# A change to a kernel

A Trainium2 kernel in raw Bass. Each change is traced through the code before it is run; then its result is given, and at the end why.

## The inputs

From the reference program:

~~~python
D_MODEL = 1024
BATCH = 1
SEQ = 512
DEPTH = 1
MIX_WIDTH = D_MODEL
GMLP_WIDTH = MIX_WIDTH // 2
RWKV_WIDTH = MIX_WIDTH - GMLP_WIDTH
HEAD_DIM = 64
GMLP_HEADS = GMLP_WIDTH // HEAD_DIM
RWKV_HEADS = RWKV_WIDTH // HEAD_DIM
CHUNK = 128
DECAY_LORA = 32
ICLR_LORA = 32
GATE_LORA = 96
RWKV_PROJ = 3 * RWKV_WIDTH + DECAY_LORA + ICLR_LORA + GATE_LORA
IN_WIDTH = 2 * GMLP_WIDTH + RWKV_PROJ
N_GROUPS = 4
EXPERTS_PER_GROUP = 8
N_EXPERTS = N_GROUPS * EXPERTS_PER_GROUP
TOP_K = 2
EXPERT_HIDDEN = 512
MOE_BLOCK = 128
RMS_EPS = 1e-6
LN_EPS = 1e-5
GN_EPS = 64e-5
DEPTH_2 = 2
PLE_DIM = 256
N_EVEN = (DEPTH_2 + 1) // 2
N_ODD = DEPTH_2 // 2
SSD_HEADS = 16
SSD_HEAD_DIM = 64
SSD_INNER = SSD_HEADS * SSD_HEAD_DIM
SSD_GROUPS = 2
SSD_HPG = SSD_HEADS // SSD_GROUPS
SSD_STATE = 128
SSD_CONV = 4
SSD_CHUNK = 128
SSD_XBC = SSD_INNER + 2 * SSD_GROUPS * SSD_STATE
SC_DIM = 1024
SC_CONV = 3
MIX_IN = SSD_INNER + SSD_XBC + SSD_HEADS + 3 * SC_DIM
MIX_OUT = SSD_INNER + SC_DIM
def setup_inputs(seed=0):
    out = dict(first_inputs(seed))
    for name, value in second_inputs(seed + 1).items():
        if name != "x":
            out[name + "_2"] = value
    return out
def setup_inputs(seed=0):
    import zlib
    import numpy as np
    out = dict(_drawn_inputs(seed))
    spreads = {}
    factors = {'ada_b': 4.974,
     'norm1_g': 3.462,
     'gmlp_ln_w': 7.621,
     'gmlp_ln_b': 29.05,
     'gmlp_bs': 3.46,
     'rwkv_w2': 6.962,
     'rwkv_a0': 2.727,
     'rwkv_k_k': 26.138,
     'rwkv_k_a': 5.449,
     'rwkv_gn_w': 27.071,
     'rwkv_gn_b': 46.335,
     'norm2_g': 3.524,
     'router_group_b': 8.0,
     'router_expert_b': 22.628,
     'ssd_conv_b_2': 8.0,
     'ssd_d_2': 4.399,
     'ssd_norm_w_2': 29.595,
     'b_qkv_2': 8.0,
     'attn_sinks_2': 8.0,
     'b_o_2': 5.052,
     'b_ple_gate_2': 8.0}
    for name, (base, spread) in spreads.items():
        noise = np.random.default_rng([zlib.crc32(name.encode()), seed]).standard_normal(out[name].shape)
        drawn = base * np.exp(spread * noise) if base else spread * noise
        out[name] = jnp.asarray(drawn.astype(out[name].dtype))
    for name, factor in factors.items():
        out[name] = (out[name] * factor).astype(out[name].dtype)
    return out
~~~

## The kernel

This version passes the check below. Parts that the changes do not touch are left out, as marked.

~~~python
from contextlib import ExitStack
import numpy as np
import concourse.bass as bass
from concourse import mybir
ALU = mybir.AluOpType
ACT = mybir.ActivationFunctionType
AX = mybir.AxisListType
F32 = mybir.dt.float32
I32 = mybir.dt.int32
F32R = mybir.dt.float32r
P = 128
SEQ = 512
D = 1024
KT = D // P
NCH = SEQ // P
HD = 64
LEVELS = 7
RAW = 4
RING = 8
UNIT = 2048
N_EXP = 32
# ... lines 22 to 44 left out
def every(v):
    v = np.asarray(v).reshape(-1)
    return np.broadcast_to(v, (P, v.size))
# ... lines 48 to 55 stand in the diff
    ("final_g", 8, lambda a: chan(a["final_norm_g"])),
] + [(n, -(-(hi - lo) // P), lambda a, lo=lo, hi=hi: chan(a["rwkv_mu"][0][lo:hi])) for n, lo, hi in MU] + [
# ... lines 58 to 82 left out
N_PAR = _n
# ... lines 84 to 88 left out
def gm2(a):
    out = np.zeros((P, 4, 512), np.float32)
    bs = np.asarray(a["gmlp_bs"][0])
    for j in range(4):
# ... lines 93 to 99 stand in the diff
    out = np.empty((N_EXP, 6, P, UNIT), np.float32)
    for n, key in enumerate(("moe_w_gate", "moe_w_up", "moe_w_down")):
        w = np.asarray(a[key][0])
# ... lines 103 to 116 left out
    for name, lo in (("zu", 0), ("r", 1024), ("k", 1536), ("v", 2048)):
# ... lines 118 to 162 left out
PLAN, N_FIRST = dense_plan()
MOE_UNITS = 6 * N_EXP
SPLIT_UNITS = [i for i, p in enumerate(PLAN) if p[0][0] not in ("ada",)]
SPLIT_NO = {i: n for n, i in enumerate(SPLIT_UNITS)}
# ... lines 167 to 172 left out
def aux_plan():
# ... lines 174 to 177 left out
    for c in range(NCH):
# ... lines 179 to 190 left out
                    a += [("mo", c, lv // 2 - 1)]
# ... lines 192 to 198 stand in the diff
    a += [("stt", c, g) for c in range(3) for g in range(2)]
# ... lines 200 to 234 left out
        self.eng, self.sem, self.n = eng, sem, 0
# ... lines 236 to 241 left out
def build(nc, x_t, params, w_dense, p_t, w_moe, out_t, stop=None):
    ctx = ExitStack()
    with ctx:
# ... lines 245 to 249 left out
        sem = Named(nc, ctx)
        ring = sb("ring", RING * UNIT)
        ring_r = nc.alloc_sbuf_tensor_at("ring_r", [P, 4 * UNIT], F32R, offset=SBUF_AT + RAW * UNIT * 4)
        par = sb("par", N_PAR)
        masks = sb("masks", 12 * P)
        reset = sb("reset", SEQ)
        mod = sb("mod", 48)
        gain = sb("gain", 64)
# ... lines 258 to 260 left out
        psD = ctx.enter_context(nc.psum_tensor("psD", [P, 2, 2, 512], F32))
        psA = ctx.enter_context(nc.psum_tensor("psA", [P, 4, 512], F32))
        ident, ones, blk = (masks[:, P * i:P * i + P] for i in range(3))
# ... lines 264 to 267 left out
        def pc(name, j=None, n=1):
            lo, w = PCOL[name]
            return par[:, lo:lo + w] if j is None else par[:, lo + j:lo + j + n]
        def flat(lo, n):
            return arena[:, lo:lo + n]
        def area(lo, tiles):
            return arena[:, lo:lo + tiles * SEQ].rearrange("p (k t) -> p k t", k=tiles)
        X, H, YC = area(0, 8), area(4096, 8), area(8192, 8)
# ... lines 276 to 278 left out
        RF, KF, VF, KKF, AF, CF, EF = (flat(o + 2048 * i, 2048) for i in range(7))
        LO = area(o + 14336, 3)
# ... lines 281 to 286 left out
        small = flat(sp + 4864, 512)
        AR = HF.rearrange("p (j c a t) -> p j c a t", j=4, c=4, a=2)
        def ring_of(u, nk, nco):
            lo = (u % RAW) * UNIT
            return ring[:, lo:lo + nk * nco].rearrange("p (k n) -> p k n", k=nk)
        def bank(name):
            return psA[:, AUX_NO[name] % 4, :]
        def dbank(group):
            return psD[:, GROUP_NO[group] % 2, :, :]
        def ready(eng, name):
            eng.wait_ge(sem("aux_ready"), AUX_NO[name] + 1)
        def freed(name):
            return sem(f"aux_free{AUX_NO[name] % 4}")
        def group_ready(eng, group):
            eng.wait_ge(sem("units_done"), last_unit(("zv",) if group[0] == "zv" else group) + 1)
        def group_freed(group):
            return sem(f"pair_free{GROUP_NO[group] % 2}")
        def loaded(eng, u):
            eng.wait_ge(sem(f"ring_full{u % RAW}"), 16 * (u // RAW + 1))
        def parts_of(u, nk, nco):
            lo = 2 * (SPLIT_NO[u] % 2) * UNIT
# ... lines 308 to 316 left out
        class Ahead:
# ... lines 318 to 323 left out
            def enter(self, group):
                self(last_unit(("zv",) if group[0] == "zv" else group) + 1)
            def leave(self, group):
                self(last_unit(("zv",) if group[0] == "zv" else group) + 2)
        def part_ready(eng, name, k):
            eng.wait_ge(sem("x_lo"), PART_NO[(name, k)] + 1)
        def part_hi_ready(eng, name, k):
# ... lines 331 to 337 stand in the diff
        MROW0, MROW = flat(sp, 2048), small
        H_P = parts(o + 3 * 2048, o + 5 * 2048, 8)
# ... lines 340 to 347 left out
        pair_rows = nc.dram_tensor("pair_rows", (2 * SEQ, D), F32, kind="Internal").ap()
# ... lines 349 to 354 left out
        MB = 8192
# ... lines 356 to 358 left out
        def take_small(n, *shape):
            lo = at[0]
# ... lines 361 to 367 left out
        LG, GD, GE, GV, OHG = (take_small(n, 4, n // 4) for n in (144, 16, 16, 16, 16))
        GM, GP, GS, M1, M2, E2, W1, W2, T4 = (take_small(4, 4, 1) for _ in range(9))
# ... lines 370 to 380 left out
        XO = flat(MB + 8704, 1024)
        SG, HB, HO = (flat(MB + 10752 + 512 * i, 512) for i in range(3))
        XEP = [area_r(MB + 8704 + 1024 * i, 2) for i in range(2)]
# ... lines 384 to 390 stand in the diff
        CUT0 = RAW
        gate_bank, up_bank, y_banks = psD[:, 0, 0, :], psD[:, 0, 1, :], psD[:, 1, :, :]
# ... lines 393 to 415 left out
        def expert_unit(e, j, tile):
# ... lines 417 to 423 stand in the diff
                sp_.wait_ge(sem("m_lo"), E.unit(j) + 1)
                dst, src = expert_unit(slice(e, e + 1), unit, slot_tile(slot))
                sp_.dma_start(dst, src).then_inc(sem(f"m_full{slot}"), 16)
            def body(E):
                sp_.wait_ge(sem("x_in"), 16)
                for j, unit in stage_units(E):
                    load(E, j, E.e if unit < 4 else E.e - 1, unit)
            for e in range(N_EXP):
# ... lines 432 to 448 stand in the diff
                                           bounds_check=SEQ - 1, oob_is_err=False)
        def scatter(pool, e, buf):
            return pool.indirect_dma_start(pair_rows, bass.IndirectOffsetOnAxis(ap=pair_i[:, e:e + 1], axis=0),
# ... lines 452 to 496 left out
        def moe_act(act, step, root, ahead, x_hi):
            for k in range(KT):
                act.wait_ge(sem("x_mixed"), k + 1)
                act.activation(YC[:, k, :], X[:, k, :], ACT.Square).then_inc(sem("sq2"), 1)
            root(small[:, :])
            for k in range(KT):
# ... lines 503 to 514 stand in the diff
                    act.activation(HT[:, m, 512 * h:512 * h + 512], bank(n_), ACT.Copy).then_inc(freed(n_), 1)
                    act.wait_ge(freed(n_), AUX_NO[n_] // 4 + 1)
                act.dma_start(token_rows[P * m:P * m + P, :], HT[:, m, :]).then_inc(sem("rows_out"), 16)
            def m_cut(E, j):
                slot = E.place(j, RAW)
                act.wait_ge(sem(f"m_full{slot}"), 16 * (E.unit(j) // RAW + 1))
                if E.unit(j) >= PARTS:
                    act.wait_ge(sem("m_used"), E.unit(j) + 1 - PARTS)
                act.activation(expert_parts(E.place(j, PARTS))[0], slot_tile(slot), ACT.Copy).then_inc(sem("m_hi"), 1)
# ... lines 524 to 530 left out
                act.wait_ge(sem("m_used"), E.unit(3) + 1)
# ... lines 532 to 541 left out
                act.wait_ge(sem("m_used"), E.unit(1) + 1 if not first else 2)
# ... lines 543 to 554 left out
            act.wait_ge(sem("units_done"), N_FIRST)
# ... lines 556 to 558 left out
            x_copy(Expert(0), 0)
# ... lines 560 to 565 stand in the diff
            for b in range(2):
                act.wait_ge(sem(f"y_stored{b}"), 16 * (N_EXP // 2 + 1))
            n_over = act.value_load(over_i[0:1, 7:8], min_val=0, max_val=MAX_OVER)
            with act.If(n_over > 0):
                with act.Fori(0, MAX_OVER) as b:
                    act.wait_ge(sem("o_xt"), b + 1)
                    act.activation(XO, x_banks, ACT.Copy).then_inc(sem("o_xe"), 1)
                    act.wait_ge(sem("o_gu"), b + 1)
                    act.activation(SG, gate_bank, ACT.Silu).then_inc(sem("o_sg"), 1)
                    act.wait_ge(sem("o_y"), b + 1)
                    act.activation(YS[0], y_banks, ACT.Copy).then_inc(sem("o_ys"), 1)
# ... lines 577 to 590 stand in the diff
        def moe_vector(dve, step, take, inv_sqrt, ahead, x_lo):
# ... lines 592 to 595 left out
            take(("ss", 2), dve.tensor_scalar(small[:, :], bank(("ss", 2)), 1.0 / D, 1e-6, ALU.mult, ALU.add))
# ... lines 597 to 605 left out
            def top(values, top_v, diff, weight, onehot, n):
                step(dve.tensor_reduce(top_v, values, AX.X, ALU.max))
                step(dve.tensor_tensor(diff, values, top_v.to_broadcast([P, 4, n]), ALU.subtract))
                step(dve.scalar_tensor_tensor(weight, diff, 0.0, bc(DESC[:, 0:n], [P, 4, n], 1),
                                              ALU.is_equal, ALU.mult))
# ... lines 611 to 618 stand in the diff
            step(dve.tensor_tensor(TMP, le, bc(OHG, [P, 4, 8, 4], 2), ALU.mult))
            step(dve.tensor_reduce(SEL, TMP, AX.X, ALU.add))
# ... lines 621 to 628 stand in the diff
            step(dve.tensor_tensor(W2, W1, E2, ALU.mult))
# ... lines 630 to 681 left out
            def body(E):
# ... lines 683 to 693 left out
                dve.wait_ge(sem("m_used"), E.unit(5) + 1)
# ... lines 695 to 697 left out
                dve.tensor_tensor(HB, SG, up_bank, ALU.mult).then_inc(sem("h_done"), 1)
# ... lines 699 to 702 left out
            x_rest(Expert(0), 0)
# ... lines 704 to 709 stand in the diff
                with dve.Fori(0, MAX_OVER) as b:
                    dve.wait_ge(sem("o_sg"), b + 1)
                    dve.tensor_tensor(HB, SG, up_bank, ALU.mult).then_inc(sem("o_h"), 1)
# ... lines 713 to 730 stand in the diff
                                             ALU.mult, ALU.mult).then_inc(sem("x_final"), 1)
                if k >= 1:
                    x_lo("x0", k - 1, X0_P, X[:, k - 1, :])
# ... lines 734 to 740 stand in the diff
            rw = pc("router_w").rearrange("p (k e) -> p k e", k=KT)
# ... lines 742 to 769 left out
            def gate_up(bank_, xe, tiles):
                for i, t in enumerate(tiles):
                    w = t.rearrange("p (k n) -> p k n", k=4)
                    for k in range(4):
                        kk_ = 4 * i + k
                        mm = pe.matmul(bank_, xe[:, P * kk_:P * kk_ + P], w[:, k, :], start=(kk_ == 0), stop=(kk_ == 7))
                    yield mm
            def down(tiles):
                for i, t in enumerate(tiles):
                    w = t.rearrange("p (k n) -> p k n", k=2)
                    for h in range(2):
                        for k in range(2):
                            kk_ = 2 * i + k
                            mm = pe.matmul(y_banks[:, h, :], HO[:, P * kk_:P * kk_ + P],
                                           w[:, k, 512 * h:512 * h + 512], start=(kk_ == 0), stop=(kk_ == 3))
                    yield mm
# ... lines 786 to 802 left out
                mm.then_inc(sem("m_used"), 1)
# ... lines 804 to 823 left out
                    mm.then_inc(sem("m_used"), 1)
# ... lines 825 to 851 left out
            with pe.If(n_over > 0):
                with pe.Fori(0, MAX_OVER) as b:
# ... lines 854 to 882 stand in the diff
        DT = [flat(21504 + 512 * i, 512) for i in range(8)]
        SELH = flat(21504, 2048).rearrange("p (h t) -> p h t", h=16)
        GB = [flat(25600 + 512 * i, 512) for i in range(4)]
# ... lines 886 to 931 left out
        def second_act(act, step, root, ahead, x_hi):
# ... lines 933 to 940 left out
            for q in range(12):
# ... lines 942 to 945 left out
                dst = YS2[:, q, :] if q < 8 else BC[:, q - 8, :]
                act.activation(dst, dbank(g)[:, b, :], ACT.Identity, scale=pc("conv_w", 36 + q),
                               bias=pc("conv_b", q)).then_inc(sem("conv_a"), 1)
                act.wait_ge(sem("conv_b"), q + 1)
                act.activation(dst, dst, ACT.Silu).then_inc(sem("xbc_done"), 1)
                if b == 1:
                    ahead.leave(g)
# ... lines 953 to 959 stand in the diff
                act.activation(BTOK[:, c].rearrange("p g n -> p (g n)"), bank(n_)[:, 0:256], ACT.Copy)\
                   .then_inc(freed(n_), 1)
            act.wait_ge(sem("last_in"), 1)
            act.activation(DEE, DEE, ACT.Exp).then_inc(sem("last_exp"), 1)
            act.activation(DEC, DEC, ACT.Exp).then_inc(sem("last_exp"), 1)
# ... lines 965 to 1102 left out
        def second_vector(dve, step, take, inv_sqrt, ahead, x_lo):
# ... lines 1104 to 1129 left out
            for q in range(12):
                g, b = ("xbc", q // 2), q % 2
                dst = YS2[:, q, :] if q < 8 else BC[:, q - 8, :]
# ... lines 1133 to 1150 left out
            dve.wait_ge(sem("dt_exp"), 1)
# ... lines 1152 to 1157 left out
                step(dve.scalar_tensor_tensor(q_, q_, 1.0 / n, s2, ALU.add, ALU.mult))
# ... lines 1159 to 1165 stand in the diff
            step(dve.tensor_copy(SELH[0:16], ident[0:16, 0:16].unsqueeze(2).to_broadcast([16, 16, P])))
# ... lines 1167 to 1415 left out
        def second_tensor(pe, aux, filled, dense, colsum, weights, product, tile_of):
# ... lines 1417 to 1465 left out
            for j in range(8):
# ... lines 1467 to 1472 left out
                for o_ in range(2):
                    h = 2 * j + o_
                    for c in range(4):
                        cs = slice(P * c, P * c + P)
                        dst = out[HD * o_:HD * o_ + HD, cs]
# ... lines 1478 to 1576 left out
        def _(sp_):
            sp_.dma_start(XF, x_t).then_inc(sem("x_in"), 16)
            sp_.dma_start(par[:, :], params).then_inc(sem("par_in"), 16)
            def load(i):
# ... lines 1581 to 1586 left out
                lo = (i % RAW) * UNIT
                sp_.dma_start(ring[:, lo:lo + nk * nco], w_dense[i, :, 0:nk * nco])\
                   .then_inc(sem(f"ring_full{i % RAW}"), 16)
            for i in range(N_FIRST):
                load(i)
                if PLAN[i][0] == ("lora_g",):
                    for n, g in ((1, "lora_wa"), (0, "lora_g")):
                        at = g1_at if n == 0 else g2_at
                        sp_.wait_ge(sem("units_done"), last_unit((g,)) + 1)
# ... lines 1596 to 1605 stand in the diff
        @block.gpsimd
# ... lines 1607 to 1649 left out
        def _(act):
            step = Steps(act, sem("act_step"))
            roots = [0]
            def root(ap):
                roots[0] += 1
                act.wait_ge(sem("root_in"), roots[0])
                act.activation(ap, ap, ACT.Sqrt).then_inc(sem("root_out"), 1)
# ... lines 1657 to 1702 left out
            for name, buf in (("r", R), ("k", K), ("v", V)):
                for h in range(2):
                    ahead.enter((name, h))
                    group_ready(act, (name, h))
                    for b in range(2):
                        j = 2 * h + b
                        act.activation(buf[:, j, :], dbank((name, h))[:, b, :], ACT.Identity,
# ... lines 1710 to 1726 stand in the diff
                act.activation(C[:, j, :], bank(("wl", j)), ACT.Sigmoid, bias=pc("w0", j))\
                   .then_inc(freed(("wl", j)), 1)
            for j in range(4):
                ready(act, ("al", j))
                act.activation(A[:, j, :], bank(("al", j)), ACT.Sigmoid, bias=pc("a0", j))\
                   .then_inc(freed(("al", j)), 1)
            act.wait_ge(sem("kk_raw"), 1)
            act.activation(EF, KKF, ACT.Square).then_inc(sem("kk_sq"), 1)
            for j in range(4):
# ... lines 1736 to 1750 stand in the diff
                    if c > 0:
                        ready(act, ("st", c - 1))
                    act.activation(buf, bank((nm, c)), ACT.Copy).then_inc(freed((nm, c)), 1)
                for lv in range(LEVELS):
                    for q in range(2):
                        ready(act, ("u", c, lv, q))
                        act.activation(UI[:, 512 * q:512 * q + 512], bank(("u", c, lv, q)), ACT.Copy)\
                           .then_inc(freed(("u", c, lv, q)), 1)
# ... lines 1759 to 1764 left out
                act.activation(UU, bank(("u0", c)), ACT.Copy).then_inc(freed(("u0", c)), 1)
                ready(act, ("sa", c))
                act.activation(SAS, bank(("sa", c)), ACT.Copy).then_inc(freed(("sa", c)), 1)
                ready(act, ("y", c))
                act.activation(V[:, :, P * c:P * c + P],
                               bank(("y", c)).rearrange("p (j t) -> p j t", j=4), ACT.Copy)\
                   .then_inc(freed(("y", c)), 1)
            for j in range(4):
                act.wait_ge(sem("gn_c"), j + 1)
# ... lines 1774 to 1781 stand in the diff
                x_hi(YC_P[0][:, k, :], YC[:, k, :])
            ahead(N_FIRST - 1)
# ... lines 1784 to 1790 left out
        def _(dve):
            step = Steps(dve, sem("dve_step"))
            asked = [0]
            def inv_sqrt(ins, ap):
                asked[0] += 1
                ins.then_inc(sem("root_in"), 1)
                dve.wait_ge(sem("root_out"), asked[0])
                step(dve.reciprocal(ap, ap))
# ... lines 1799 to 1805 left out
            def take(name, ins):
                ins.then_inc(freed(name), 1)
                dve.wait_ge(freed(name), AUX_NO[name] // 4 + 1)
            def cut(n):
# ... lines 1810 to 1813 left out
                dve.tensor_tensor(lo_, ring_of(u, nk, nco), hi, ALU.subtract).then_inc(sem("w_lo"), 1)
            ahead = Ahead(cut)
            ahead.limit = last_unit(("lora_g",))
            def x_lo(name, k, both, src):
                part_hi_ready(dve, name, k)
# ... lines 1819 to 1825 stand in the diff
            take(("ss", 1), dve.tensor_scalar(small[:, :], bank(("ss", 1)), 1.0 / D, 1e-6, ALU.mult, ALU.add))
            inv_sqrt(dve.nop(), small[:, :])
            for k in range(KT):
                ins = dve.tensor_tensor(H[:, k, :], X[:, k, :], small[:, :], ALU.mult)
            step(ins)
            ready(dve, ("mod",))
            take(("mod",), dve.tensor_tensor(mod[:, 0:16], bank(("mod",))[:, 0:16], pc("ada_b", 0, 16), ALU.add))
# ... lines 1833 to 1852 left out
            for name, buf in (("r", R), ("k", K), ("v", V)):
                for h in range(2):
                    ahead.enter((name, h))
                    for b in range(2):
                        j = 2 * h + b
                        dve.wait_ge(sem("shift_a"), n + 1)
                        ins = dve.scalar_tensor_tensor(
                            buf[:, j, 1:SEQ], dbank((name, h))[:, b, 0:SEQ - 1], pc("mu_r", n),
                            buf[:, j, 1:SEQ], ALU.mult, ALU.add)
                        ins.then_inc(sem("shift_b"), 1)
                        n += 1
# ... lines 1864 to 1880 stand in the diff
            step(ins)
            dve.nop().then_inc(sem("kk_raw"), 1)
            for j in range(4):
                dve.wait_ge(freed(("al", j)), AUX_NO[("al", j)] // 4 + 1)
# ... lines 1885 to 1915 left out
            step(dve.tensor_tensor(cum, cum, half.unsqueeze(2).to_broadcast([P, 16, P]), ALU.subtract))
# ... lines 1917 to 1923 stand in the diff
            def cv(t, j):
                return t[:, j, :].rearrange("p (c t) -> p c t", c=4)
# ... lines 1926 to 1936 stand in the diff
            dve.wait_ge(sem("bk"), 8)
            dve.wait_ge(sem("ar"), 8)
            for c in range(4):
                n_ = ("gm", c)
                ready(dve, n_)
                bs = G2[:, 0, :].rearrange("p (j t) -> p j t", j=4)
# ... lines 1943 to 1949 stand in the diff
                        pass
# ... lines 1951 to 1969 left out
                for lv in range(LEVELS):
# ... lines 1971 to 1993 left out
                    if lv in (2, 4):
                        n_ = ("mo", c, lv // 2 - 1)
                        ready(dve, n_)
                        lo = 16 + 8 * c + 4 * (lv // 2 - 1)
# ... lines 1998 to 2027 left out
            for j in range(4):
                inverse(counts_[j], NB[:, j, :])
                step(dve.tensor_tensor(E[:, j, :], E[:, j, :], NB[:, j, :], ALU.mult))
                step(dve.tensor_scalar(E[:, j, :], E[:, j, :], pc("gn_w", j), pc("gn_b", j), ALU.mult, ALU.add))
                step(dve.tensor_tensor(YC[:, 4 + j, :], YC[:, 4 + j, :], E[:, j, :], ALU.add))
            for j in range(4):
# ... lines 2034 to 2040 stand in the diff
                x_lo("yc", k, YC_P, YC[:, k, :])
            for h in range(4):
                ahead.enter(("w_out", h))
                group_ready(dve, ("w_out", h))
                for b in range(2):
                    j = 2 * h + b
                    dve.scalar_tensor_tensor(X[:, j, :], dbank(("w_out", h))[:, b, :], mod[:, 16 + j:17 + j],
                                             X[:, j, :], ALU.mult, ALU.add).then_inc(sem("x_mixed"), 1)
# ... lines 2049 to 2058 left out
        def _(pe):
            done_aux = [0]
            def aux(name):
                n = done_aux[0]
                assert AUX[n] == name, (AUX[n], name)
                done_aux[0] += 1
                if n >= 4:
                    pe.wait_ge(sem(f"aux_free{n % 4}"), n // 4)
                return psA[:, n % 4, :]
            def filled(mm):
                mm.then_inc(sem("aux_ready"), 1)
# ... lines 2070 to 2072 left out
            def product(out, w, x, start, stop_):
# ... lines 2074 to 2077 left out
            def keep_clock(bank_, n):
                for _ in range(n):
                    pe.matmul(bank_, ones, masks[:, 0:SEQ], start=True, stop=True)
            def dense(group, rhs, widths=(P, P), at=None, order=lambda k: k):
                n = GROUP_NO[group]
                if n >= 2:
                    pe.wait_ge(sem(f"pair_free{n % 2}"), n // 2)
                keep_clock(psD[:, n % 2, 0, :], WARM.get(at, 0))
                units = UNITS_OF[group]
                k0, total = 0, sum(nk for _, nk, _ in units)
                for u, nk, nco in units:
                    w = weights(u, nk, nco)
                    offs = [sum(widths[:b]) for b in range(len(widths))]
                    def column(b, k):
                        off, width = offs[b], widths[b]
                        return product(psD[0:width, n % 2, b, :], [v[:, k, off:off + width] for v in w],
                                       rhs(order(k0 + k)), k0 + k == 0, k0 + k == total - 1)
                    if at is not None:
                        for k in range(nk):
                            part_ready(pe, at, order(k0 + k))
                            for b in range(len(widths)):
                                mm = column(b, k)
                    else:
                        for b in range(len(widths)):
                            for k in range(nk):
                                mm = column(b, k)
                    mm.then_inc(sem("units_done"), 1)
                    k0 += nk
            def tile_of(both):
                return lambda k: (both[0][:, k, :], both[1][:, k, :])
            def colsum(name, src, tiles, m=ones, ready_at=None):
                out = aux(name)
                for k in range(tiles):
                    if ready_at is not None:
                        pe.wait_ge(sem(ready_at[0]), ready_at[1](k))
                    mm = pe.matmul(out, m, src(k), start=(k == 0), stop=(k == tiles - 1))
                filled(mm)
# ... lines 2115 to 2150 left out
            hr = tile_of(H_P)
# ... lines 2152 to 2158 stand in the diff
            pe.wait_ge(sem("lora_w"), 1)
# ... lines 2160 to 2166 stand in the diff
            for j in range(4):
# ... lines 2168 to 2270 left out
            pe.wait_ge(sem("lora_g"), 1)
# ... lines 2272 to 2274 left out
            for h in range(4):
# ... lines 2276 to 2282 stand in the diff
STOP = None
def kernel(**inputs):
# ... lines 2285 to 2287 left out
    dense = np.zeros((len(PLAN) + 2, P, UNIT), np.float32)
# ... lines 2289 to 2306 left out
~~~

## The check

Each version is built for the chip and then run in the instruction-level simulator with its race detector on. The run must end, and the outputs must be finite and agree with the reference within bounds. A version can fail by a data race, a semaphore race, a deadlock, NaN or inf, wrong values, a read of memory that it has not written, or a refusal by the build. The simulator fills memory that was never written with NaN and refuses most reads of bytes that still belong to an earlier tile.

## Change 1, to the kernel above

~~~diff
--- before.py
+++ after.py
@@ -48,8 +48,8 @@
 def rows(w, k0, nk, cols):
     w = np.asarray(w)[k0 * P:(k0 + nk) * P][:, cols]
     return w.reshape(nk, P, -1).transpose(1, 0, 2)
-MU = [("mu_r", 0, 512), ("mu_k", 512, 1024), ("mu_v", 1024, 1536), ("mu_xw", 1536, 1568),
-      ("mu_xa", 1568, 1600), ("mu_xg", 1600, 1696)]
+MU = [("mu_r", 0, 512), ("mu_k", 512, 1024), ("mu_v", 1024, 1536), ("mu_xwa", 1536, 1600),
+      ("mu_xg", 1600, 1696)]
 PARAMS = [
     ("c", 8, lambda a: chan(a["c"])), ("ada_b", 48, lambda a: chan(a["ada_b"][0])),
     ("norm1_g", 8, lambda a: chan(a["norm1_g"][0])), ("norm2_g", 8, lambda a: chan(a["norm2_g"][0])),
@@ -93,7 +93,7 @@
         for o in range(2):
             out[64 * o:64 * o + 64, 0, P * j:P * j + P] = bs[2 * j + o]
     out[0:32, 1] = np.asarray(a["rwkv_w2"][0])
-    out[0:32, 2] = np.asarray(a["rwkv_a2"][0])
+    out[32:64, 2] = np.asarray(a["rwkv_a2"][0])
     out[0:96, 3] = np.asarray(a["rwkv_g2"][0])
     return out.reshape(P, UNIT)
 def moe_units(a):
@@ -192,7 +192,7 @@
         a += [("u0", c), ("sa", c), ("y", c)] + ([("st", c)] if c < NCH - 1 else [])
     a += [("gnm", j) for j in range(4)] + [("gnv", j) for j in range(4)] + [("gg", j) for j in range(4)]
     a += [("ss", 2), ("lg",)] + [("ht", m, h) for m in range(4) for h in range(2)] + [("rank",), ("idx",)]
-    a += [("comb", k) for k in range(KT)] + [("ss", 3)]
+    a += [("comb", k) for k in range(4)]
     a += [("da_t",), ("last",)]
     a += [("bct", c) for c in range(4)] + [("xst", c, h) for c in range(4) for h in range(2)]
     a += [("cb", g) for g in range(2)]
@@ -331,7 +331,7 @@
             eng.wait_ge(sem("x_hi"), PART_NO[(name, k)] + 1)
         g1_at, g2_at = ((RAW + 2 * (SPLIT_NO[last_unit((g,))] % 2)) * UNIT for g in ("lora_g", "lora_wa"))
         G1, G2 = ring[:, g1_at:g1_at + UNIT], ring[:, g2_at:g2_at + UNIT].rearrange("p (k n) -> p k n", k=4)
-        LORAS = [(("lora_wa",), 0, 32, 0), (("lora_wa",), 1, 32, 1), (("lora_g",), 0, 96, 2)]
+        LORAS = [(("lora_wa",), 64, 0), (("lora_g",), 96, 2)]
         VTMP = flat(sp + 2816, 2048)
         LM = [CF[:, 0:1024], flat(o + 14336, 1024)]
         UI = CF[:, 1024:2048]
@@ -384,7 +384,12 @@
         XEP = [[v, w] for v, w in zip(XEP, (area_r(MB + 22528 + 1024 * i, 2) for i in range(2)))]
         HTP = [area_r(MB + 11776, 1), area_r(MB + 24576, 1)]
         W3 = area_r(MB + 18432, 8)
+        over_w3 = flat(MB + 18432, 2 * UNIT)
         YS = [flat(MB + 12288 + 1024 * i, 1024) for i in range(2)]
+        def comb_bank(n):
+            return bank(("comb", n)) if n < 4 else psD[:, (n - 4) // 2, (n - 4) % 2, :]
+        def comb_at(k, m):
+            return comb_bank(2 * m + k // 4)[:, P * (k % 4):P * (k % 4) + P]
         DIAG = [flat(4096 + P * i, P) for i in range(8)]
         YG = [flat(5120 + 1024 * i, 1024) for i in range(7)] + [flat(MB + 14336, 1024)]
         SQ3 = area(MB + 15360, 8)
@@ -417,7 +422,11 @@
             return tile, w_moe[e, j].rearrange("e p n -> p (e n)")
         def slot_tile(s):
             return ring[:, s * UNIT:(s + 1) * UNIT]
-        def moe_sync(sp_):
+        def over_tile(j):
+            if j % 4 < 2:
+                return slot_tile((N_FIRST + 2 + j % 4) % RAW)
+            return over_w3[:, (j % 4 - 2) * UNIT:(j % 4 - 1) * UNIT]
+        def moe_sync(sp_, load_dense):
             sp_.wait_ge(sem("units_done"), N_FIRST)
             def load(E, j, e, unit):
                 slot = E.place(j, RAW)
@@ -432,17 +441,26 @@
                 body(Expert(e))
             for j, unit in ((2, 4), (3, 5)):
                 load(Expert(N_EXP), j - 2, N_EXP - 1, unit)
-            sp_.wait_ge(sem("m_used"), MOE_UNITS)
             sp_.wait_ge(sem("m_lo"), CUT0 + MOE_UNITS)
+            for i in range(N_FIRST, N_FIRST + 2):
+                load_dense(i)
             sp_.wait_ge(sem("over_ready"), 1)
             n_over = sp_.value_load(over_i[0:1, 7:8], min_val=0, max_val=MAX_OVER)
             with sp_.If(n_over > 0):
+                sp_.wait_ge(sem("m_used"), MOE_UNITS)
                 for b in range(MAX_OVER):
                     ex = sp_.value_load(over_i[0:1, b:b + 1], min_val=0, max_val=N_EXP - 1)
                     for j in range(6):
-                        dst, src = expert_unit(bass.ds(ex, 1), j, slot_tile(j))
+                        if j == 4:
+                            sp_.wait_ge(sem("o_gu"), b + 1)
+                        dst, src = expert_unit(bass.ds(ex, 1), j, over_tile(j))
                         sp_.dma_start(dst, src).then_inc(sem("o_weights"), 16)
                     sp_.wait_ge(sem("o_stored"), (b + 1) * 16)
+            sp_.wait_ge(sem("pairs_out"), 1)
+            for m in range(4):
+                sp_.dma_start(YG[4 + m], pair_rows[P * (4 + m):P * (5 + m), :]).then_inc(sem(f"y_in{m}"), 16)
+            for m in range(4):
+                sp_.wait_ge(sem(f"y_in{m}"), 32)
         def gather(pool, e, buf):
             return pool.indirect_dma_start(buf, None, token_rows,
                                            bass.IndirectOffsetOnAxis(ap=idx[:, e:e + 1], axis=0),
@@ -503,12 +521,12 @@
                 act.wait_ge(sem("xn2"), k + 1)
                 act.activation(H[:, k, :], H[:, k, :], ACT.Identity, bias=mod[:, 24 + k:25 + k])\
                    .then_inc(sem("h2"), 1)
-            act.wait_ge(sem("gd"), 1)
-            act.activation(GE, GD, ACT.Exp).then_inc(sem("ge"), 1)
+            act.wait_ge(sem("logit_diff"), 1)
+            act.activation(GE, GD, ACT.Exp).then_inc(sem("logit_exp"), 1)
             for m in range(4):
                 if m == 2:
-                    act.wait_ge(sem("e2_in"), 1)
-                    act.activation(E2, E2, ACT.Exp).then_inc(sem("e2"), 1)
+                    act.wait_ge(sem("logit_diff"), 2)
+                    act.activation(E2, E2, ACT.Exp).then_inc(sem("logit_exp"), 1)
                 for h in range(2):
                     n_ = ("ht", m, h)
                     ready(act, n_)
@@ -560,6 +578,10 @@
             for e in range(N_EXP):
                 body(Expert(e))
             h_copy(Expert(N_EXP))
+            ahead.limit = len(PLAN)
+            for i in range(2):
+                act.wait_ge(sem("m_used"), MOE_UNITS - 2 + i)
+                ahead(N_FIRST + i)
             act.wait_ge(sem("m_used"), MOE_UNITS)
             act.wait_ge(sem(f"y_stored{(N_EXP - 1) % 2}"), 16 * (N_EXP // 2))
             act.activation(YS[(N_EXP - 1) % 2], y_banks, ACT.Copy).then_inc(sem("y_copied"), 1)
@@ -577,14 +599,17 @@
                     act.wait_ge(sem("o_stored"), (b + 1) * 16)
             act.wait_ge(sem("rows_out"), 16 * 4)
             act.wait_ge(sem("diag"), 1)
-            for n in (0, 4, 1, 5, 2, 6, 3, 7):
-                act.dma_start(YG[n], pair_rows[P * n:P * n + P, :]).then_inc(sem("y_in"), 16)
-            ahead.limit = len(PLAN)
-            ahead(N_FIRST + 1)
-            for k in range(KT):
-                act.wait_ge(sem("x_moe"), k + 1)
-                act.activation(SQ3[:, k, :], X[:, k, :], ACT.Square).then_inc(sem("sq3"), 1)
-            root(small[:, :])
+            act.nop().then_inc(sem("pairs_out"), 1)
+            for m in range(4):
+                act.dma_start(YG[m], pair_rows[P * m:P * m + P, :]).then_inc(sem(f"y_in{m}"), 16)
+            for m in range(4):
+                for k in range(KT):
+                    act.wait_ge(sem("x_moe"), KT * m + k + 1)
+                    act.activation(SQ3[:, k, P * m:P * m + P], X[:, k, P * m:P * m + P], ACT.Square)\
+                       .then_inc(sem("sq3"), 1)
+                if m > 0:
+                    root(small[:, P * (m - 1):P * m])
+            root(small[:, P * 3:P * 4])
             for k in range(KT):
                 act.wait_ge(sem("x_final"), k + 1)
                 x_hi(X0_P[0][:, k, :], X[:, k, :])
@@ -611,8 +636,8 @@
                 step(dve.tensor_reduce(T4, weight, AX.X, ALU.max))
                 step(dve.tensor_tensor(onehot, weight, T4.to_broadcast([P, 4, n]), ALU.is_equal))
             top(LG[:, :, 0:4], GM, GD, GV, OHG, 4)
-            dve.nop().then_inc(sem("gd"), 1)
-            dve.wait_ge(sem("ge"), 1)
+            dve.nop().then_inc(sem("logit_diff"), 1)
+            dve.wait_ge(sem("logit_exp"), 1)
             step(dve.tensor_reduce(GS, GE, AX.X, ALU.add))
             step(dve.reciprocal(GP, GS))
             le = LG[:, :, 4:36].rearrange("p m (g e) -> p m e g", g=4)
@@ -621,8 +646,8 @@
             top(SEL, M1, D1, V8, OH1, 8)
             step(dve.scalar_tensor_tensor(SEL2, OH1, NEG, SEL, ALU.mult, ALU.add))
             top(SEL2, M2, D1, V8, OH2, 8)
-            dve.tensor_tensor(E2, M2, M1, ALU.subtract).then_inc(sem("e2_in"), 1)
-            dve.wait_ge(sem("e2"), 1)
+            dve.tensor_tensor(E2, M2, M1, ALU.subtract).then_inc(sem("logit_diff"), 1)
+            dve.wait_ge(sem("logit_exp"), 2)
             step(dve.tensor_scalar(T4, E2, 1.0, None, ALU.add))
             step(dve.reciprocal(T4, T4))
             step(dve.tensor_tensor(W1, GP, T4, ALU.mult))
@@ -704,6 +729,8 @@
             for e in range(N_EXP):
                 body(Expert(e))
             h_rest(Expert(N_EXP))
+            ahead.limit = len(PLAN)
+            ahead(N_FIRST + 1)
             dve.wait_ge(sem("over_ready"), 1)
             n_over = dve.value_load(over_i[0:1, 7:8], min_val=0, max_val=MAX_OVER)
             with dve.If(n_over > 0):
@@ -713,18 +740,22 @@
                     dve.wait_ge(sem("o_ht"), b + 1)
                     dve.tensor_copy(HO, h_bank).then_inc(sem("o_hte"), 1)
                     dve.wait_ge(sem("o_stored"), (b + 1) * 16)
-            ahead.limit = len(PLAN)
-            ahead(N_FIRST + 1)
-            for k in range(KT):
-                n_ = ("comb", k)
-                ready(dve, n_)
-                dve.scalar_tensor_tensor(X[:, k, :], bank(n_), mod[:, 40 + k:41 + k], X[:, k, :],
-                                         ALU.mult, ALU.add).then_inc(sem("x_moe"), 1)
-                dve.wait_ge(sem("x_moe"), k + 1)
-                dve.nop().then_inc(freed(n_), 1)
-            ready(dve, ("ss", 3))
-            take(("ss", 3), dve.tensor_scalar(small[:, :], bank(("ss", 3)), 1.0 / D, 1e-6, ALU.mult, ALU.add))
-            inv_sqrt(dve.nop(), small[:, :])
+            def mean_root(m):
+                blk_ = slice(P * m, P * m + P)
+                dve.wait_ge(sem("ss3"), m + 1)
+                step(dve.tensor_scalar(small[:, blk_], comb_bank(m)[:, 0:P], 1.0 / D, 1e-6, ALU.mult, ALU.add))
+                inv_sqrt(dve.nop(), small[:, blk_])
+            for m in range(4):
+                for k in range(KT):
+                    dve.wait_ge(sem("combined"), 2 * m + k // 4 + 1)
+                    dve.scalar_tensor_tensor(X[:, k, P * m:P * m + P], comb_at(k, m),
+                                             mod[:, 40 + k:41 + k], X[:, k, P * m:P * m + P],
+                                             ALU.mult, ALU.add).then_inc(sem("x_moe"), 1)
+                if m > 0:
+                    mean_root(m - 1)
+            mean_root(3)
+            for k in range(4):
+                dve.nop().then_inc(freed(("comb", k)), 1)
             for k in range(KT + 1):
                 if k < KT:
                     dve.scalar_tensor_tensor(X[:, k, :], X[:, k, :], pc("final_g", k), small[:, :],
@@ -734,7 +765,7 @@
             if stop == 2:
                 dve.wait_ge(sem("x_final"), KT)
                 dve.nop().then_inc(sem("result"), 1)
-        def moe_tensor(pe, aux, filled, dense, colsum, product):
+        def moe_tensor(pe, aux, filled, dense, colsum, product, keep_clock):
             colsum(("ss", 2), lambda k: YC[:, k, :], KT, ready_at=("sq2", lambda k: k + 1))
             pe.wait_ge(sem("h2"), KT)
             out = aux(("lg",))
@@ -854,29 +885,44 @@
                     pe.wait_ge(sem("o_x"), (b + 1) * 16)
                     x_rows(None, 0, "o_xt")
                     pe.wait_ge(sem("o_xe"), b + 1)
-                    pe.wait_ge(sem("o_weights"), (b + 1) * 96)
-                    for mm in gate_up(gate_bank, XO, [slot_tile(0), slot_tile(1)]):
+                    pe.wait_ge(sem("o_weights"), (b + 1) * 96 - 32)
+                    for mm in gate_up(gate_bank, XO, [over_tile(0), over_tile(1)]):
                         pass
-                    for mm in gate_up(up_bank, XO, [slot_tile(2), slot_tile(3)]):
+                    for mm in gate_up(up_bank, XO, [over_tile(2), over_tile(3)]):
                         pass
                     mm.then_inc(sem("o_gu"), 1)
                     pe.wait_ge(sem("o_h"), b + 1)
                     h_rows("o_ht")
                     pe.wait_ge(sem("o_hte"), b + 1)
-                    for mm in down([slot_tile(4), slot_tile(5)]):
+                    pe.wait_ge(sem("o_weights"), (b + 1) * 96)
+                    for mm in down([over_tile(4), over_tile(5)]):
                         pass
                     mm.then_inc(sem("o_y"), 1)
                     pe.wait_ge(sem("o_stored"), (b + 1) * 16)
             pe.wait_ge(sem("diag"), 1)
-            pe.wait_ge(sem("y_in"), 16 * 8)
-            for k in range(KT):
-                out = aux(("comb", k))
-                for m in range(4):
+            for k in range(4):
+                aux(("comb", k))
+            keep_clock(comb_bank(0), 9)
+            def square_sum(m):
+                blk_ = slice(P * m, P * m + P)
+                pe.wait_ge(sem("x_moe"), KT * (m + 1) if m == 0 else 4 * (m + 1))
+                for k in range(KT):
+                    pe.wait_ge(sem("sq3"), KT * m + k + 1)
+                    mm = pe.matmul(comb_bank(m)[:, 0:P], ones, SQ3[:, k, blk_], start=(k == 0), stop=(k == KT - 1))
+                mm.then_inc(sem("ss3"), 1)
+            for m in range(4):
+                pe.wait_ge(sem(f"y_in{m}"), 32)
+                for k in range(KT):
                     for ch in range(2):
-                        mm = pe.matmul(out[:, P * m:P * m + P], YG[4 * ch + m][:, P * k:P * k + P],
+                        mm = pe.matmul(comb_at(k, m), YG[4 * ch + m][:, P * k:P * k + P],
                                        DIAG[4 * ch + m], start=(ch == 0), stop=(ch == 1))
-                filled(mm)
-            colsum(("ss", 3), lambda k: SQ3[:, k, :], KT, ready_at=("sq3", lambda k: k + 1))
+                    if k % 4 == 3:
+                        mm.then_inc(sem("combined"), 1)
+                if m > 0:
+                    square_sum(m - 1)
+            square_sum(3)
+            for k in range(4):
+                filled(pe.nop())
         YS2, BC = area(4096, 16), area(12288, 4)
         XDT = flat(14336, 4096).rearrange("p (c n) -> p c n", c=4)
         HIN = [flat(18432 + 1024 * c, 1024) for c in range(3)]
@@ -953,7 +999,7 @@
             ahead.leave(("dt",))
             act.wait_ge(sem("dt_abs"), 1)
             act.activation(DT[2][0:16], DT[1][0:16], ACT.Exp, scale=-1.0).then_inc(sem("dt_exp"), 1)
-            act.activation(gain[0:16, 56:57], pc("a_log")[0:16], ACT.Exp).then_inc(sem("a_exp"), 1)
+            act.activation(gain[0:16, 56:57], pc("a_log")[0:16], ACT.Exp).then_inc(sem("dt_exp"), 1)
             for c in range(4):
                 n_ = ("bct", c)
                 ready(act, n_)
@@ -1159,7 +1205,7 @@
             step(dve.scalar_tensor_tensor(q_, q_, 1.0, s_, ALU.add, ALU.mult))
             step(dve.tensor_scalar(x, x, 0.0, None, ALU.max))
             step(dve.scalar_tensor_tensor(q_, q_, 2.0, x, ALU.mult, ALU.add))
-            dve.wait_ge(sem("a_exp"), 1)
+            dve.wait_ge(sem("dt_exp"), 2)
             da, acs = DT[6][0:16], DT[7][0:16]
             step(dve.tensor_scalar(da, q_, gain[0:16, 56:57], -1.0, ALU.mult, ALU.mult))
             step(dve.tensor_tensor_scan(acs, reset[0:16, :], da, 0.0, ALU.mult, ALU.add))
@@ -1596,10 +1642,10 @@
                         sp_.dma_start(ring[:, at:at + UNIT], w_dense[len(PLAN) + n]).then_inc(sem(f"gm{n + 1}_in"), 16)
             if stop == 1:
                 return finish(sp_)
-            moe_sync(sp_)
+            moe_sync(sp_, load)
             if stop == 2:
                 return finish(sp_)
-            for i in range(N_FIRST, len(PLAN)):
+            for i in range(N_FIRST + 2, len(PLAN)):
                 load(i)
             second_sync(sp_)
             finish(sp_)
@@ -1710,17 +1756,16 @@
                                        scale=gain[:, 8 + n:9 + n]).then_inc(sem("shift_a"), 1)
                         n += 1
                     ahead.leave((name, h))
-            for g, b, w, i in LORAS:
-                if b == 0:
-                    ahead.enter(g)
-                    group_ready(act, g)
-                act.activation(LO[0:w, i, :], dbank(g)[0:w, b, :], ACT.Identity,
+            for g, w, i in LORAS:
+                ahead.enter(g)
+                group_ready(act, g)
+                act.activation(LO[0:w, i, :], dbank(g)[0:w, 0, :], ACT.Identity,
                                scale=gain[0:w, 8 + n:9 + n]).then_inc(sem("shift_a"), 1)
                 n += 1
                 ahead.leave(g)
             act.wait_ge(sem("shift_b"), 13)
             act.activation(LO[0:32, 0, :], LO[0:32, 0, :], ACT.Tanh).then_inc(sem("lora_w"), 1)
-            act.wait_ge(sem("shift_b"), 15)
+            act.wait_ge(sem("shift_b"), 14)
             act.activation(LO[0:96, 2, :], LO[0:96, 2, :], ACT.Sigmoid).then_inc(sem("lora_g"), 1)
             for j in range(4):
                 ready(act, ("wl", j))
@@ -1736,15 +1781,15 @@
                 root(NB[:, j, :])
             act.wait_ge(sem("cum"), 1)
             act.activation(gain[:, 32:48], gain[:, 48:64], ACT.Exp).then_inc(sem("chunk_gain"), 1)
-            for k_, name in ((0, "exp_r"), (1, "exp_a"), (2, "exp_b")):
+            for k_ in range(3):
                 act.wait_ge(sem("cum"), k_ + 1)
                 if k_ == 0:
                     ready(act, ("gm", 3))
-                    act.activation(VTMP, EF, ACT.Exp).then_inc(sem(name), 1)
+                    act.activation(VTMP, EF, ACT.Exp).then_inc(sem("decay_exp"), 1)
                 elif k_ == 1:
-                    act.activation(CF, CF, ACT.Exp).then_inc(sem(name), 1)
+                    act.activation(CF, CF, ACT.Exp).then_inc(sem("decay_exp"), 1)
                 else:
-                    act.activation(EF, EF, ACT.Exp, scale=-1.0).then_inc(sem(name), 1)
+                    act.activation(EF, EF, ACT.Exp, scale=-1.0).then_inc(sem("decay_exp"), 1)
             for c in range(NCH):
                 for nm, buf in (("bt", BTK), ("kt", KTK), ("vt", VTK)):
                     ready(act, (nm, c))
@@ -1774,8 +1819,7 @@
                 act.activation(C[:, j, :], E[:, j, :], ACT.Square).then_inc(sem("gn_sq"), 1)
             for j in range(4):
                 root(NB[:, j, :])
-            act.wait_ge(sem("ya"), 1)
-            act.wait_ge(sem("yb"), 1)
+            act.wait_ge(sem("y_halves"), 2)
             ahead.limit = N_FIRST - 1
             ahead(last_unit(("w_out", 0)))
             for k in range(KT):
@@ -1819,7 +1863,7 @@
                 dve.tensor_tensor(both[1][:, k, :], src, both[0][:, k, :], ALU.subtract).then_inc(sem("x_lo"), 1)
             dve.wait_ge(sem("par_in"), 16)
             lo = PCOL["mu_r"][0]
-            dve.tensor_scalar(gain[:, 8:23], par[:, lo:lo + 15], -1.0, 1.0, ALU.mult, ALU.add)\
+            dve.tensor_scalar(gain[:, 8:22], par[:, lo:lo + 14], -1.0, 1.0, ALU.mult, ALU.add)\
                .then_inc(sem("omm"), 1)
             step(dve.tensor_scalar(gain[:, 24:28], pc("k_a"), -1.0, 1.0, ALU.mult, ALU.add))
             ready(dve, ("ss", 1))
@@ -1864,17 +1908,16 @@
                     dve.wait_ge(sem("shift_b"), n)
                     dve.nop().then_inc(group_freed((name, h)), 1)
                     ahead.leave((name, h))
-            for g, b, w, i in LORAS:
+            for g, w, i in LORAS:
                 ahead.enter(g)
                 dve.wait_ge(sem("shift_a"), n + 1)
-                dve.scalar_tensor_tensor(LO[0:w, i, 1:SEQ], dbank(g)[0:w, b, 0:SEQ - 1],
+                dve.scalar_tensor_tensor(LO[0:w, i, 1:SEQ], dbank(g)[0:w, 0, 0:SEQ - 1],
                                          pc("mu_r", n)[0:w], LO[0:w, i, 1:SEQ], ALU.mult, ALU.add)\
                    .then_inc(sem("shift_b"), 1)
                 n += 1
-                if b == 1 or i == 2:
-                    dve.wait_ge(sem("shift_b"), n)
-                    dve.nop().then_inc(group_freed(g), 1)
-                    ahead.leave(g)
+                dve.wait_ge(sem("shift_b"), n)
+                dve.nop().then_inc(group_freed(g), 1)
+                ahead.leave(g)
             dve.wait_ge(sem("gm2_in"), 16)
             for j in range(4):
                 ins = dve.tensor_scalar(KK[:, j, :], K[:, j, :], pc("k_k", j), None, ALU.mult)
@@ -1917,7 +1960,7 @@
             dve.nop().then_inc(sem("cum"), 1)
             step(dve.tensor_tensor(CF, EF, CF, ALU.subtract))
             dve.nop().then_inc(sem("cum"), 1)
-            dve.wait_ge(sem("exp_r"), 1)
+            dve.wait_ge(sem("decay_exp"), 1)
             dve.nop().then_inc(sem("cum"), 1)
             arr = [AR[:, j, :, 1, :] for j in range(4)]
             ara = [AR[:, j, :, 0, :] for j in range(4)]
@@ -1926,11 +1969,11 @@
             vt = VTMP.rearrange("p (k t) -> p k t", k=4)
             for j in range(4):
                 dve.tensor_tensor(arr[j], cv(R, j), cv(vt, j), ALU.mult).then_inc(sem("ar"), 1)
-            dve.wait_ge(sem("exp_a"), 1)
+            dve.wait_ge(sem("decay_exp"), 2)
             for j in range(4):
                 dve.scalar_tensor_tensor(ara[j], cv(KK, j), -1.0, cv(C, j), ALU.mult, ALU.mult)\
                    .then_inc(sem("ar"), 1)
-            dve.wait_ge(sem("exp_b"), 1)
+            dve.wait_ge(sem("decay_exp"), 3)
             for j in range(4):
                 dve.tensor_tensor(A[:, j, :], A[:, j, :], E[:, j, :], ALU.mult).then_inc(sem("bk"), 1)
                 dve.tensor_tensor(K[:, j, :], K[:, j, :], E[:, j, :], ALU.mult).then_inc(sem("bk"), 1)
@@ -1943,7 +1986,7 @@
                 t1 = T1[:, 0, :].rearrange("p (j t) -> p j t", j=4)
                 take(n_, dve.tensor_tensor(t1, bank(n_).rearrange("p (j t) -> p j t", j=4), bs, ALU.add))
                 step(dve.tensor_tensor(YC[:, 0:4, P * c:P * c + P], YC[:, 0:4, P * c:P * c + P], t1, ALU.mult))
-            dve.nop().then_inc(sem("ya"), 1)
+            dve.nop().then_inc(sem("y_halves"), 1)
             for c in range(NCH):
                 for q in range(4):
                     for nm, buf in (("ab", AB), ("ak", AK)):
@@ -2034,7 +2077,7 @@
                 n_ = ("gg", j)
                 ready(dve, n_)
                 take(n_, dve.tensor_tensor(YC[:, 4 + j, :], YC[:, 4 + j, :], bank(n_), ALU.mult))
-            dve.nop().then_inc(sem("yb"), 1)
+            dve.nop().then_inc(sem("y_halves"), 1)
             ahead.limit = N_FIRST - 1
             ahead(last_unit(("w_out", 0)))
             for k in range(KT):
@@ -2152,7 +2195,7 @@
             for name in ("zu", "r", "k", "v"):
                 for h in range(2):
                     dense((name, h), hr)
-            dense(("lora_wa",), hr, (32, 32))
+            dense(("lora_wa",), hr, (64,))
             dense(("lora_g",), hr, (96,))
             g2, ws = G2, G1[:, 0:1024].rearrange("p (h t) -> p h t", h=8)
             pe.wait_ge(sem("gm2_in"), 16)
@@ -2160,7 +2203,7 @@
             for j in range(4):
                 filled(pe.matmul(aux(("wl", j)), g2[0:32, 1, P * j:P * j + P], LO[0:32, 0, :], start=True, stop=True))
             for j in range(4):
-                filled(pe.matmul(aux(("al", j)), g2[0:32, 2, P * j:P * j + P], LO[0:32, 1, :], start=True, stop=True))
+                filled(pe.matmul(aux(("al", j)), g2[32:64, 2, P * j:P * j + P], LO[32:64, 0, :], start=True, stop=True))
             pe.wait_ge(sem("kk_sq"), 1)
             for j in range(4):
                 filled(pe.matmul(aux(("kn", j)), blk, E[:, j, :], start=True, stop=True))
@@ -2276,7 +2319,7 @@
                 dense(("w_out", h), tile_of(YC_P), at="yc" if h == 0 else None)
             if stop == 1:
                 return
-            moe_tensor(pe, aux, filled, dense, colsum, product)
+            moe_tensor(pe, aux, filled, dense, colsum, product, keep_clock)
             if stop == 2:
                 return
             second_tensor(pe, aux, filled, dense, colsum, weights, product, tile_of)
~~~

### Trace

1. Hunks in order.
- MU: `mu_xw` and `mu_xa` become one column, `mu_xwa`.
- gm2: a2 moves to partitions 32:64.
- aux plan: eight `comb` plus `("ss", 3)` become four `comb`.
- LORAS: two entries.
- Definitions: `over_w3`, `comb_bank`, `comb_at`, `over_tile`.
- moe_sync: two dense loads early, new overflow slots, half of the YG loads.
- moe_act: `logit_diff`/`logit_exp`, early cuts, `pairs_out`, `y_in{m}`, squares and roots per token block.
- moe_vector: same names, early `ahead`, `mean_root`, updates per block.
- moe_tensor: overflow waits, combine and sums per block.
- Second layer: `a_exp` becomes the second `dt_exp`.
- First layer: LoRA shift over 64 rows, `decay_exp`, `y_halves`, `dense` with (64,).

2. LoRA columns. The mu table has 12 + 1 + 1 = 14 columns. `gain[:, 8:22]` covers n = 0..13, and the last reads are `gain[0:w, 20:21]` and `21:22`. `shift_b` reaches 12 after r, k, v, then 13 for wa and 14 for g; the waits are 13 and 14. Tanh touches rows 0:32 only. PE reads `LO[32:64, 0, :]` after `lora_w`, which ACT raises after `shift_b` 13, so DVE's write of those rows is finished.

3. Is the `al` matmul legal? `g2[32:64, 2, ...]` and `LO[32:64, 0, :]` both start at partition 32 with K = 32, a row tile position the Trainium skill allows. gm2 fills `out[32:64, 2]`. wl and al matmuls use row tiles 0 and 32, but neighbouring ones (wl 3, al 0) have consecutive aux numbers and so different banks. Reuse of a bank waits for ACT's `freed`. The row-tile collision closes on those bank numbers.

4. Merged semaphores. `decay_exp` comes from ACT alone in the order VTMP, CF, EF, with waits 1, 2, 3. `cum` 3 is raised after `decay_exp` 1, so no cycle. `logit_exp` and `dt_exp` are also two ACT increments each, waits 1 then 2. ACT is strict FIFO and the increments ride on engine instructions. `logit_diff` and `y_halves` come from DVE alone. No wait can be met by the wrong increment.

5. Early dense loads. SP waits `m_lo` >= CUT0 + MOE_UNITS = 4 + 192. The per-unit wait `E.unit(j) + 1` fits an initial offset of 4, so 196 means every raw slot is cut. Loads N_FIRST and N_FIRST + 1 take slots N_FIRST % 4 and the next. `over_tile(0)` and `(1)` take the other two slots, so they stay apart.

6. Could ACT's early cut overwrite live expert parts? A hi/lo pair takes 2 UNIT. `ring_r` has 4 UNIT, two pairs, and W3 has 8 * 512 = 4096, one pair, which suggests PARTS = 3. Unit 189 then has place 0, 190 place 1, 191 place 2. `m_used` >= 190 frees 189, and >= 191 frees 190. Dense split units before N_FIRST count by size as zu 2, zv 2, r, k, v 6, lora 2, w_out 4, in all 16, which is even, so N_FIRST takes pair 0 and N_FIRST + 1 pair 1. `expert_parts` and `dense_plan` are left out, so the match is inferred. DVE's lo cut reads hi and its waits are left out, as in the passing `cut`.

7. Is there a cycle in that move? ACT's cuts need SP's loads, which need the last DVE cuts. Those stand in DVE's expert loop, before its `ahead`. PE's last down units need `h_copy` and `h_rest`, both before the new code. ACT then copies y. Nothing in that chain waits backwards.

8. Overflow weights. Tiles 0,1 go to slots, 2,3 to `over_w3` (26624..30720), 4,5 to the slots again after `o_gu` b+1. PE waits 96b + 64. The fifth and sixth DMAs cannot contribute, because SP holds them behind `o_gu`, which follows that wait. The down product waits 96(b+1). SP waits `m_used` 192 before touching W3. SQ3 (23552..27648) overlaps `over_w3`, but ACT waits `o_stored` before squaring.

9. YG loads. `pairs_out` is a nop after ACT's waits on `y_stored`, `o_stored`, `rows_out` and `diag`. A nop does not signal completion of earlier engine work, yet those waits cover the stored rows themselves. ACT's early cuts write `ring_r`, not YG. YG[7] is 22528..23552, next to SQ3 without overlap, and YS ends at 22528. PE waits 32, the full sum of two DMAs per `y_in{m}`, so a partial count cannot pass.

10. Combine banks. Block m uses banks 2m and 2m+1: psA for m = 0, 1, then psD[0], psD[1]. `combined` is 2m + 1 after k = 3 and 2m + 2 after k = 7, equal to DVE's waits. m = 0: DVE reads bank 0 while PE writes bank 1. `square_sum(0)` writes bank 0 with `x_moe` >= 8. `square_sum(1)` writes bank 1, 8 again, all of block 0 read. `square_sum(2)` writes bank 2, 12, the four reads of bank 2 done. `square_sum(3)` writes bank 3, 16. The `sq3` waits are stronger still. Each start/stop pair closes before another start in its bank.

11. `keep_clock(comb_bank(0), 9)` now precedes `y_in`. It follows four `aux` waits, and expert reads of psA are awaited by PE before it goes on (`o_xe`, `o_hte` in the overflow; the main loop's lines are left out). psD holds gate, up and y banks until block 2; `y_in2` >= 32 follows ACT's y copy and store.

12. Could the next `dense` overwrite psD while DVE reads block 3? `pair_free` does not count these reads. But `square_sum(3)` waits `sq3` 32, which is behind `x_moe` 32, so DVE's reads have ended.

13. Roots. DVE: update(m), then mean_root(m-1). ACT: squares(m), then root(m-1). PE: combine(m), then square_sum(m-1). For m = 1: `ss3` 1 needs `sq3` 8, already possible; the root follows squares 9..16, which need only DVE's updates. The last trip adds square_sum(3), root(3), mean_root(3). Both counters rise by four, and in that order each item needs only earlier items of the other engines, so no cycle.

14. Aux bookkeeping. Four `aux`, four `filled(pe.nop())`, four DVE `freed`. Nobody waits ready on a comb, so the early-firing PE nop misleads no reader. The DVE frees follow `mean_root(3)`, whose steps await the last bank read. Later names shift by five and take bank and count from AUX_NO. Named semaphores: nine removed names become four (−5), `y_in` becomes four (+3), and `pairs_out`, `combined`, `ss3` add three, about one more. Recounting: `exp_*` −2, gd/ge/e2_in/e2 −2, `a_exp` −1, ya/yb −1 give −6, plus 3 and 3 is zero net.

15. Weighing. Every printed count closes. The riskiest new access is ACT's early cut into `ring_r`, ordered by `act.wait_ge(sem("m_used"), MOE_UNITS - 2 + i)` and resting on place parity that is only partly visible. Next is reuse of psD, closed by the `sq3` wait. The forecast is a pass.

Verdict before the run: it passes the check (chance of passing: 82 in 100).

### Result

The version passed the check.

## Why change 1 passed

A near version failed with a data race:

~~~text
PsumBankConflict: PSUM bank conflict (core 0): PE WRITE(psA) and the earlier DVE READ(psA) both use PSUM bank 5, partitions 0-31, and nothing orders them: the earlier instruction is DVE instruction #729 and engine PE is only synchronized with DVE instructions through #726.
[cut]
~~~

From that version to this one:

~~~diff
--- before.py
+++ after.py
@@ -387,6 +387,8 @@
         over_w3 = flat(MB + 18432, 2 * UNIT)
         YS = [flat(MB + 12288 + 1024 * i, 1024) for i in range(2)]
-        def comb_bank(k):
-            return bank(("comb", k)) if k < 4 else psD[:, (k - 4) // 2, (k - 4) % 2, :]
+        def comb_bank(n):
+            return bank(("comb", n)) if n < 4 else psD[:, (n - 4) // 2, (n - 4) % 2, :]
+        def comb_at(k, m):
+            return comb_bank(2 * m + k // 4)[:, P * (k % 4):P * (k % 4) + P]
         DIAG = [flat(4096 + P * i, P) for i in range(8)]
         YG = [flat(5120 + 1024 * i, 1024) for i in range(7)] + [flat(MB + 14336, 1024)]
@@ -742,10 +744,10 @@
                 blk_ = slice(P * m, P * m + P)
                 dve.wait_ge(sem("ss3"), m + 1)
-                step(dve.tensor_scalar(small[:, blk_], comb_bank(0)[:, blk_], 1.0 / D, 1e-6, ALU.mult, ALU.add))
+                step(dve.tensor_scalar(small[:, blk_], comb_bank(m)[:, 0:P], 1.0 / D, 1e-6, ALU.mult, ALU.add))
                 inv_sqrt(dve.nop(), small[:, blk_])
             for m in range(4):
                 for k in range(KT):
-                    dve.wait_ge(sem("combined"), KT * m + k + 1)
-                    dve.scalar_tensor_tensor(X[:, k, P * m:P * m + P], comb_bank(k)[:, P * m:P * m + P],
+                    dve.wait_ge(sem("combined"), 2 * m + k // 4 + 1)
+                    dve.scalar_tensor_tensor(X[:, k, P * m:P * m + P], comb_at(k, m),
                                              mod[:, 40 + k:41 + k], X[:, k, P * m:P * m + P],
                                              ALU.mult, ALU.add).then_inc(sem("x_moe"), 1)
@@ -904,7 +906,8 @@
             def square_sum(m):
                 blk_ = slice(P * m, P * m + P)
+                pe.wait_ge(sem("x_moe"), KT * (m + 1) if m == 0 else 4 * (m + 1))
                 for k in range(KT):
                     pe.wait_ge(sem("sq3"), KT * m + k + 1)
-                    mm = pe.matmul(comb_bank(0)[:, blk_], ones, SQ3[:, k, blk_], start=(k == 0), stop=(k == KT - 1))
+                    mm = pe.matmul(comb_bank(m)[:, 0:P], ones, SQ3[:, k, blk_], start=(k == 0), stop=(k == KT - 1))
                 mm.then_inc(sem("ss3"), 1)
             for m in range(4):
@@ -912,7 +915,8 @@
                 for k in range(KT):
                     for ch in range(2):
-                        mm = pe.matmul(comb_bank(k)[:, P * m:P * m + P], YG[4 * ch + m][:, P * k:P * k + P],
+                        mm = pe.matmul(comb_at(k, m), YG[4 * ch + m][:, P * k:P * k + P],
                                        DIAG[4 * ch + m], start=(ch == 0), stop=(ch == 1))
-                    mm.then_inc(sem("combined"), 1)
+                    if k % 4 == 3:
+                        mm.then_inc(sem("combined"), 1)
                 if m > 0:
                     square_sum(m - 1)
~~~

The place most likely to break is PE reusing a combine bank that DVE is still reading.

The near version put tile `k` in `comb_bank(k)` for every `m`. PE's second block therefore wrote other columns of banks from which DVE was still taking block 0. Its `square_sum` also returned to `comb_bank(0)`. No `x_moe` wait guarded either. The message names a PE write to `psA` in bank 5 after DVE read #729, with PE synchronized only through #726. The likely pair is a block 1 combine matmul and a block 0 `scalar_tensor_tensor`; the message does not name the source lines.

Here `comb_bank(2 * m + k // 4)` gives each block two banks of its own, and `combined` rises only when a bank's four tiles are written. Each sum reuses bank `m` behind `pe.wait_ge(sem("x_moe"), KT * (m + 1) if m == 0 else 4 * (m + 1))`, that is 8, 8, 12, 16. The last reads of banks 0 to 3 give `x_moe` 4, 8, 12, 16, so every wait is enough.

The rule comes from the message and from the Trainium skill's PSUM page: accesses by two engines to one bank and quadrant need ordering even at disjoint columns. On a chip that overlap can raise a collision and corrupt data; not run.

The trace in hindsight. The forecast was right. Step 10 decided it, with banks 2m and 2m+1 and the thresholds 8, 8, 12, 16, all of which recount.

False in step 10: "The `sq3` waits are stronger still". The first matmul of `square_sum(0)` waits for `sq3` 1, while bank 0 is read up to `x_moe` 4. Only the `x_moe` wait of 8 protects it; for m = 1, 2, 3 the first `sq3` waits are 9, 17, 25.

False in step 14: "nine removed names become four (−5)". Ten names become four, −6, as its own recount gives.

Step 15 ranked the early cut and `psD` above this `psA` reuse. Step 6 rested on left-out lines and inferred `PARTS` and parity; step 5 inferred the offset of `m_lo`. The pass shows only that the simulator found no fault there; it does not confirm the inferred values.

To carry over. When a combine is split into column blocks so that PE and DVE overlap, list for each PSUM bank its last DVE read and the next PE write, and check that PE's wait count covers that read before the first matmul, not only before the last.
